# A change to a kernel

A Trainium2 kernel in Tile for eight cores. Each change is traced through the code before it is run; then its result is given, and at the end why.

## The inputs

From the reference program:

~~~python
D_MODEL = 1024
BATCH = 1
SEQ = 1024
DEPTH = 1
GRID_W = 64
D_CONV = 512
CONV_WIDTH = 31
N_HEADS = 8
HEAD_DIM = 64
D_ATTN = N_HEADS * HEAD_DIM
WIN_H_MAX = 8
WIN_W = 16
N_EXPERTS = 64
TOP_K = 8
N_GROUPS = 8
TOPK_GROUPS = 4
D_EXPERT = 256
D_SHARED = 256
ROUTE_SCALE = 2.5
DISPATCH_BLOCK = 128
EPS = 1e-6
SPLITS = (D_CONV, 2 * D_CONV, 2 * D_CONV + D_ATTN, 2 * D_CONV + 2 * D_ATTN,
          2 * D_CONV + 3 * D_ATTN, 2 * D_CONV + 3 * D_ATTN + D_MODEL)
D_IN = 2 * D_CONV + 3 * D_ATTN + 2 * D_MODEL
kernel_name = 'hybrid_conformer_natten_moe_block'
_drawn_inputs = setup_float32
def setup_float32(seed: int = 0) -> dict:
    key = jax.random.key(0)
    ks = jax.random.split(key, 24)
    L = DEPTH
    f32 = jnp.float32
    def nrm(k, shape, scale):
        return jax.random.normal(k, shape, f32) * scale
    return {
        'x': nrm(ks[0], (BATCH, SEQ, D_MODEL), 1.0),
        'norm_mix_g': 1.0 + nrm(ks[1], (L, D_MODEL), 0.02),
        'w_in': nrm(ks[2], (L, D_MODEL, D_IN), D_MODEL ** -0.5),
        'q_norm_g': 1.0 + nrm(ks[3], (L, HEAD_DIM), 0.02),
        'k_norm_g': 1.0 + nrm(ks[4], (L, HEAD_DIM), 0.02),
        'rpb': nrm(ks[5], (L, N_HEADS, 2 * WIN_H_MAX - 1, 2 * WIN_W - 1), 0.5),
        'conv_dw_w': nrm(ks[6], (L, CONV_WIDTH, 1, D_CONV), CONV_WIDTH ** -0.5),
        'conv_dw_b': nrm(ks[7], (L, D_CONV), 0.02),
        'conv_ln_g': 1.0 + nrm(ks[8], (L, D_CONV), 0.02),
        'conv_ln_b': nrm(ks[9], (L, D_CONV), 0.02),
        'w_conv_out': nrm(ks[10], (L, D_CONV, D_MODEL), D_CONV ** -0.5),
        'w_attn_out': nrm(ks[11], (L, D_ATTN, D_MODEL), D_ATTN ** -0.5),
        'w_o': nrm(ks[12], (L, D_MODEL, D_MODEL), D_MODEL ** -0.5),
        'norm_ffn_g': 1.0 + nrm(ks[13], (L, D_MODEL), 0.02),
        'w_router': nrm(ks[14], (L, D_MODEL, N_EXPERTS), D_MODEL ** -0.5),
        'router_bias': nrm(ks[15], (L, N_EXPERTS), 0.01),
        'w_exp_gate': nrm(ks[16], (L, N_EXPERTS, D_MODEL, D_EXPERT), D_MODEL ** -0.5),
        'w_exp_up': nrm(ks[17], (L, N_EXPERTS, D_MODEL, D_EXPERT), D_MODEL ** -0.5),
        'w_exp_down': nrm(ks[18], (L, N_EXPERTS, D_EXPERT, D_MODEL), D_EXPERT ** -0.5),
        'w_sh_gate': nrm(ks[19], (L, D_MODEL, D_SHARED), D_MODEL ** -0.5),
        'w_sh_up': nrm(ks[20], (L, D_MODEL, D_SHARED), D_MODEL ** -0.5),
        'w_sh_down': nrm(ks[21], (L, D_SHARED, D_MODEL), D_SHARED ** -0.5),
    }
def setup_float32(seed=0):
    import zlib
    import numpy as np
    out = dict(_drawn_inputs(seed))
    spreads = {}
    factors = {'q_norm_g': 2.783, 'k_norm_g': 2.877}
    for name, (base, spread) in spreads.items():
        noise = np.random.default_rng([zlib.crc32(name.encode()), seed]).standard_normal(out[name].shape)
        drawn = base * np.exp(spread * noise) if base else spread * noise
        out[name] = __import__('jax').numpy.asarray(drawn.astype(out[name].dtype))
    for name, factor in factors.items():
        out[name] = (out[name] * factor).astype(out[name].dtype)
    return out
def setup_inputs():
    return {k: jnp.asarray(v).astype(jnp.bfloat16) for k, v in setup_float32(0).items()}
~~~

## The kernel

This version passes the check below. Parts that the changes do not touch are left out, as marked.

~~~python
import numpy as np
import ml_dtypes
from concourse import bass, mybir
from concourse.replica_groups import get_cc_xor_peer_info
BF = mybir.dt.bfloat16
F16 = mybir.dt.float16
F32 = mybir.dt.float32
ALU = mybir.AluOpType
ACTF = mybir.ActivationFunctionType
AX = mybir.AxisListType
EPS = 1e-6
BIG = 1e30
C8 = ("core_a", "core_b", "hbm")
GROUP = [list(range(8))]
CAP = 32
FULL = CAP
LAST = 4
def input_shard_spec():
    return {
        "x": (None, C8, None),
        "rpb": (None, C8, None, None),
        "conv_dw_w": (None, None, None, C8),
        "conv_dw_b": (None, C8),
    }
def kernel(tc, ins, outs):
# ... lines 26 to 29 left out
    V, A, G = nc.vector, nc.scalar, nc.gpsimd
    def after(inst, earlier):
        tc.add_manual_dep(inst.ins, earlier.ins.name,
                          mybir.DependencyInfo(mybir.DependencyClass.Sync, mybir.DependencyReason.DATA), reason="order")
    flow = []
    DEPTH = 3
    def bulk(out, in_):
        i = ld(out=out, in_=in_)
        if len(flow) >= DEPTH:
            after(i, flow[-DEPTH])
        flow.append(i)
        return i
    def bulk_rows(dst, src, step=128):
        k = src.shape[0] // 128
        q = step // 128
        v = src.rearrange("(k p) f -> p k f", p=128)
        for i in range(0, k, q):
            bulk(dst[:, i:i + q], v[:, i:i + q])
    def hold(trigger):
        flow.extend([trigger] * DEPTH)
    def exchange(dst, src, stream, behind=None, **pat):
        with tc.collective(replica_groups=GROUP, shared_outs=[dst], sems=1, stream=stream) as cc:
            inc = cc.remote_dma_broadcast_einops(dst, src, remote_sem=cc.sems[0], **pat)
            trigger = cc.last_trigger
            if behind is not None:
                tc.add_manual_dep(trigger.ins, behind.ins.name,
                                  mybir.DependencyInfo(mybir.DependencyClass.NoSync, mybir.DependencyReason.DATA), reason="order")
            cc.wait_inc(cc.sems[0], inc, acquire=[dst])
            return trigger
    def gather(moves, own):
        sems = [(tc.alloc_semaphore(f"arrived{q}", fresh=True), tc.alloc_semaphore(f"sent{q}", fresh=True)) for q, _, _, _ in moves]
        def engines(peer):
            return bin(peer.peer_dma_mask).count("1")
        def peer_of(logical, rank, arm):
            return get_cc_xor_peer_info(logical, rank, node_id_4=arm.node_id_4)
# ... lines 65 to 82 left out
    with tc.sbuf_pool(name="persist", bufs=1) as pp:
# ... lines 84 to 86 left out
        def b1(shape, dt, name, slot=None):
            if slot is None:
                slot = order[turn[0] % len(order)]
                turn[0] += 1
            return ps.tile(shape, dt, name=name, tag=f"s{slot}", bufs=1)
        def b2(shape, dt, name):
            return ps.tile(shape, dt, name=name, tag="b2", bufs=2)
        lnd = pp.tile([128, 1], F32, name="lnd")
        xo = pp.tile([128, 1024], BF, name="xo")
        ld(out=xo[:], in_=ins["x"][0])
        gm1 = pp.tile([1, 1024], BF, name="gm1")
        expo = pp.tile([128, 8], F32, name="expo")
        V.memset(expo[:], -0.5)
        A.activation(lnd[:], expo[:, 0:1], ACTF.Square)
        lda = nc.scalar.dma_start
        def const(arr, dt, name):
            t = pp.tile(list(arr.shape), dt, name=name)
            src = nc.inline_tensor(arr, name=name + "_c")
            lda(out=t[:], in_=src[:, :])
            return t
# ... lines 107 to 110 left out
        c16 = const(np.concatenate([np.eye(128), np.tile(np.eye(32), (4, 1)), np.triu(np.ones((128, 128)), 1), shift,
                                    np.tile(np.arange(1, CAP + 1), (128, 1)), 2 * np.eye(128)], 1).astype(f16np), F16, "c16")
# ... lines 113 to 115 left out
        rpd = nc.dram_tensor("rpd", [17, 160], BF)
# ... lines 117 to 120 left out
        ones = pp.tile([128, 128], F16, name="ones")
        G.memset(ones[:], 1.0)
        wca = pp.tile([128, 8, 1024], BF, name="wca")
        wcv, wat = wca[:, 0:4], wca[:, 4:8]
        wo = pp.tile([128, 8, 1024], BF, name="wo")
        wsg = pp.tile([128, 8, 512], BF, name="wsg")
        wsd = pp.tile([128, 2, 1024], BF, name="wsd")
        wrt = pp.tile([128, 8, 64], BF, name="wrt")
        NPRE = 5
        weg = [pp.tile([128, 8, 512], BF, name=f"weg{e}") for e in range(NPRE)]
        wed = [pp.tile([128, 2, 1024], BF, name=f"wed{e}") for e in range(NPRE)]
        lnr = pp.tile([128, 2, 512], F16, name="lnr")
        gfb = pp.tile([128, 1024], BF, name="gfb")
        rbb = pp.tile([128, 64], BF, name="rbb")
        ctr = pp.tile([128, 8, 64], F16, name="ctr")
        atr = pp.tile([128, 8, 64], F16, name="atr")
        gr = pp.tile([128, 8, 256], F16, name="gr")
        z = pp.tile([128, 512], F16, name="z")
        zt = pp.tile([128, 512], F16, name="zt")
        zs = pp.tile([128, 512], F16, name="zs")
        cat = pp.tile([128, 8, 128], F16, name="cat")
        lnst = pp.tile([128, 16], F32, name="lnst")
        gh = pp.tile([128, 8], F32, name="gh")
        whl = lnr[:].rearrange("p i (k e) -> p i k e", e=64)
        with tc.manual_schedule(engines={mybir.EngineType.PE, mybir.EngineType.DVE, mybir.EngineType.Activation}):
            with tc.sbuf_pool(name="p1", bufs=1) as p1:
                wi = p1.tile([128, 8, 576], BF, name="wi")
                win = ins["w_in"][0].rearrange("(k p) f -> p k f", p=128)
                def wcols(parts):
                    return [ld(out=wi[:, :, off:off + width], in_=win[:, :, bass.ds(pid * width + base, width)])
                            for off, base, width in parts]
                wcols(((0, 1024, 64), (64, 1536, 64), (128, 2048, 64)))
                dwz = p1.tile([124, 2, 4, 32], BF, name="dwz")
# ... lines 154 to 157 left out
                cs = np.clip(cols - 8, 0, 48)
                inside = (cols[None, :] >= cs[:, None]) & (cols[None, :] < cs[:, None] + 16)
                msk = np.where(np.concatenate([inside, inside], 0), 0.0, BIG).astype(bf16np)
                flip = np.zeros((128, 128), np.float32)
                for i in range(64):
                    flip[63 - i, i] = flip[127 - i, 64 + i] = -1.0
                braw = p1.tile([128, 14, 64], BF, name="braw")
                junk = p1.tile([128, 512], F16, name="junk")
                junkv = p1.tile([128, 512], BF, name="junkv")
                ss = p1.tile([128, 2], F32, name="ss")
                A.activation(junk[:], xo[:, 0:512], ACTF.Square, scale=1.0 / 32, accum_out=ss[:, 0:1])
                V.tensor_tensor_reduce(out=junkv[:], in0=xo[:, 512:1024], in1=xo[:, 512:1024], scale=1.0 / 1024, scalar=0.0,
                                       op0=ALU.mult, op1=ALU.add, accum_out=ss[:, 1:2])
                rs = p1.tile([128, 1], F32, name="rs")
# ... lines 172 to 177 left out
                for i in range(2):
                    hx = p1.tile([128, 512], F16, name=f"hx{i}")
                    V.scalar_tensor_tensor(out=hx[:], in0=xo[:, i * 512:(i + 1) * 512], scalar=rs[:], in1=gmb[:, i],
                                           op0=ALU.mult, op1=ALU.mult)
                    hps = b1([128, 4, 128], F16, "hps", i)
                    for k in range(4):
                        nc.tensor.transpose(hps[:, k, :], hx[:, k * 128:(k + 1) * 128], id16)
                    hto = p1.tile([128, 512], F16, name=f"hto{i}")
                    A.copy(hto[:], hps[:].rearrange("p k t -> p (k t)"))
                    htos.append(hto)
                    hts.append(p1.tile([128, 8, 4, 128], F16, name=f"ht{i}"))
                hd = [t[:].rearrange("p r k t -> p r (k t)") for t in hts]
                with tc.collective(replica_groups=GROUP, shared_outs=hd, sems=2, stream="A") as cc:
# ... lines 191 to 199 left out
                def hcol(k, lo, hi):
                    return hts[k // 4][:, lo:hi, k % 4, :]
# ... lines 202 to 210 left out
                qg = p1.tile([64, 2], BF, name="qg")
                ld(out=qg[:, 0:1], in_=ins["q_norm_g"][0].unsqueeze(1))
                ld(out=qg[:, 1:2], in_=ins["k_norm_g"][0].unsqueeze(1))
                dwb0 = p1.tile([128, 2], BF, name="dwb0")
                for i in range(4):
                    ld(out=dwb0[i * 32:(i + 1) * 32, :], in_=ins["conv_dw_b"][0].rearrange("(g c) -> c g", g=2))
                qgf = p1.tile([64, 1], F32, name="qgf")
                dwb = p1.tile([128, 2], F32, name="dwb")
                def warm(n, ptile):
                    for _ in range(n):
                        mm(ptile[:, 0:512], lhsT=id16, rhs=xo[:, 0:512], start=True, stop=True)
                warm(13, b2([128, 512], F32, "warm"))
                for c in ((320, 2560, 128), (448, 3584, 128)):
# ... lines 224 to 228 left out
                lnb = p1.tile([128, 2, 512], BF, name="lnb")
                bulk(lnb[:, 0], ins["conv_ln_g"][0:1, :].to_broadcast([128, 512]))
                bulk(lnb[:, 1], ins["conv_ln_b"][0:1, :].to_broadcast([128, 512]))
                bulk_rows(wo, ins["w_o"][0])
                bulk(gfb[:], ins["norm_ffn_g"][0:1, :].to_broadcast([128, 1024]))
                bulk(rbb[:], ins["router_bias"][0:1, :].to_broadcast([128, 64]))
                bulk(wrt[:], ins["w_router"][0].rearrange("(k p) f -> p k f", p=128))
# ... lines 236 to 238 left out
                def expert_loads(g, d, first):
                    loads = []
                    for dst, name in ((g[:, :, 0:256], "w_exp_gate"), (g[:, :, 256:512], "w_exp_up")):
                        src = ins[name][0].rearrange("e (k p) f -> p e k f", p=128)
                        for k in (0, 4):
                            loads.append((dst[:, k:k + 4], src[:, bass.ds(first, 1), k:k + 4].rearrange("p e k f -> p (e k) f")))
                    src = ins["w_exp_down"][0].rearrange("e (k p) f -> p e k f", p=128)
                    for k in range(2):
                        loads.append((d[:, k:k + 1], src[:, bass.ds(first, 1), k:k + 1].rearrange("p e k f -> p (e k) f")))
                    return loads
                def load_expert(e):
                    for dst, src in expert_loads(weg[e], wed[e], pid * 8 + e):
                        bulk(dst, src)
                qkf = p1.tile([128, 8, 128], F32, name="qkf")
                qn = p1.tile([128, 8, 128], F16, name="qn")
                vt = p1.tile([128, 8, 64], F16, name="vt")
                qT = p1.tile([64, 1024], F16, name="qT")
                kT = p1.tile([64, 1024], F16, name="kT")
                qss = p1.tile([128, 16], F32, name="qss")
                qrs = p1.tile([128, 16], F32, name="qrs")
                wtab = p1.tile([128, 2, 36], F16, name="wtab")
                diag = p1.tile([128, 72, 32], F16, name="diag")
# ... lines 261 to 263 left out
                def proj_qk(i, ks):
                    for t in range(i * 4, i * 4 + 4):
                        for k in ks:
                            mm(qk[i][:, t % 4 * 2:t % 4 * 2 + 2, :].rearrange("p a b -> p (a b)"), lhsT=hcol(k, t, t + 1), rhs=wi[:, k, 0:128],
                               start=(k == 0 and t % 4 == 0), stop=(k == 7 and t % 4 == 3), skip_group_check=True)
                def proj_v(ks):
                    for t in range(8):
                        for k in ks:
                            mm(vps[:, t, :], lhsT=hcol(k, t, t + 1), rhs=wi[:, k, 128:192],
                               start=(k == 0 and t == 0), stop=(k == 7 and t == 7), skip_group_check=True)
                def make_diag(g):
                    V.tensor_tensor(out=diag[:, g * 36:g * 36 + 36], in0=i32.unsqueeze(1).to_broadcast([128, 36, 32]),
                                    in1=wtab[:, g].unsqueeze(2).to_broadcast([128, 36, 32]), op=ALU.mult)
                for kh in range(2):
# ... lines 278 to 281 left out
                    if kh == 0:
                        for g in range(2):
                            mm(wps[:, g * 36:g * 36 + 36], lhsT=dwz[:, g].rearrange("p a b -> p (a b)"), rhs=sh16[0:124, :], start=g == 0,
                               stop=g == 1, skip_group_check=True)
                        V.tensor_scalar(wtab[:].rearrange("p g j -> p (g j)"), wps[:], 0.5, None, op0=ALU.mult)
                        make_diag(0)
                u = p1.tile([128, 2, 264], F16, name="u")
                V.memset(u[:, :, 0:4], 0.0)
                V.memset(u[:, :, 260:264], 0.0)
                uu = p1.tile([64, 1024], F16, name="uu")
                bt = p1.tile([128, 14, 64], BF, name="bt")
                bi = p1.tile([128, 9, 64], BF, name="bi")
                def square_qk(i):
                    A.activation(qkf[:, i * 4:i * 4 + 4, :].rearrange("p a b -> p (a b)"), qk[i][:].rearrange("p a b -> p (a b)"),
                                 ACTF.Square, scale=0.125)
                def rms_qk(i):
                    s8 = slice(i * 8, i * 8 + 8)
                    V.tensor_reduce(out=qss[:, s8], in_=qkf[:, i * 4:i * 4 + 4, :].rearrange("p a (b d) -> p (a b) d", d=64),
                                    axis=AX.X, op=ALU.add)
                    V.tensor_scalar(qss[:, s8], qss[:, s8], EPS, None, op0=ALU.add)
                    G.tensor_tensor(out=qrs[:, s8], in0=qss[:, s8], in1=expo[:, 0:8], op=ALU.pow)
                def norm_qk(i):
                    V.tensor_tensor(out=qn[:, i * 4:i * 4 + 4, :].rearrange("p a (b d) -> p (a b) d", d=64), in0=qk[i][:],
                                    in1=qrs[:, i * 8:i * 8 + 8].unsqueeze(2).to_broadcast([128, 8, 64]), op=ALU.mult)
                def transpose_qk(i):
                    tps = b1([128, 4, 128], F16, "tps", 3)
                    for t in range(4):
                        nc.tensor.transpose(tps[:, t, :], qn[:, i * 4 + t, :], id16)
                    cl = slice(i * 512, i * 512 + 512)
                    A.activation(qT[:, cl], tps[0:64].rearrange("p a b -> p (a b)"), ACTF.Copy, scale=qgf[:])
                    V.tensor_copy(kT[:, cl], tps[64:128].rearrange("p a b -> p (a b)"))
                aps = {}
                def proj_conv(h, ks):
                    if h not in aps:
                        aps[h] = b1([128, 512], F32, f"aps{h}", 1 + h)
                    for k in ks:
                        mm(aps[h][:], lhsT=wi[:, k, 192:320], rhs=hcol(k, h * 4, h * 4 + 4), start=k == 0, stop=k == 7)
                ths = {}
                def gate_conv(h):
                    ths[h] = p1.tile([64, 512], F16, name="th", bufs=2)
                    A.activation(ths[h][:], aps[h][64:128], ACTF.Tanh, scale=0.5)
                def gated(h):
                    V.scalar_tensor_tensor(out=uu[:, h * 512:(h + 1) * 512], in0=ths[h][:], scalar=1.0, in1=aps[h][0:64],
                                           op0=ALU.add, op1=ALU.mult)
                def phases(g):
                    for p in range(4):
                        V.tensor_copy(u[p * 32:(p + 1) * 32, g, 4:260], uu[g * 32:g * 32 + 32, bass.ds(p, 256, step=4)])
                def conv(g):
                    for j in range(9):
                        mm(cps[:, g * 256:(g + 1) * 256], lhsT=diag[:, g * 36 + j * 4:g * 36 + j * 4 + 4, :].rearrange("p q c -> p (q c)"),
                           rhs=u[:, g, j:j + 256], start=(g == 0 and j == 0), stop=(g == 1 and j == 8), skip_group_check=True)
                square_qk(0)
                A.copy(vt[:], vps[:])
                square_qk(1)
                rms_qk(0)
# ... lines 337 to 353 left out
                oa = p1.tile([128, 8, 64], F16, name="oa")
                blk = {}
                def rows(b):
                    if b < 2:
                        return 0, 8, bt[:, 6 - 2 * b:14 - 2 * b, :]
                    if b < 6:
                        return 2 * b - 4, 9, bi[:]
                    return 8, 8, bt[:, 14 - 2 * b:22 - 2 * b, :]
                def att_scores(b):
                    r0, nr, bias = rows(b)
                    n = nr * 64
                    sps = b2([128, 1024], F32, "sps")
                    mm(sps[:, 0:512], lhsT=qT[:, b * 128:(b + 1) * 128], rhs=kT[:, r0 * 64:r0 * 64 + 512], start=True, stop=True)
                    if nr == 9:
                        mm(sps[:, 512:576], lhsT=qT[:, b * 128:(b + 1) * 128], rhs=kT[:, r0 * 64 + 512:r0 * 64 + 576], start=True, stop=True)
                    blk[b] = sps
                def att_exp(b):
                    r0, nr, bias = rows(b)
                    n, sps = nr * 64, blk[b]
                    sm = p1.tile([128, 576], F32, name="sm", bufs=2)
                    mn = p1.tile([128, 1], F32, name="mn", bufs=2)
                    V.tensor_tensor_reduce(out=sm[:, 0:n], in0=sps[:, 0:n], in1=bias.rearrange("p a b -> p (a b)"), scale=1.0, scalar=3e38,
                                           op0=ALU.add, op1=ALU.min, accum_out=mn[:])
                    pe = p1.tile([128, 576], F16, name="pe", bufs=3)
                    sume = p1.tile([128, 1], F32, name="sume", bufs=3)
                    A.activation(pe[:, 0:n], sm[:, 0:n], ACTF.Exp, scale=-1.0, bias=mn[:], accum_out=sume[:])
                    blk[b] = (pe, sume)
                def att_transpose(b):
# ... lines 382 to 388 left out
                    pT = p1.tile([128, 5, 128], F16, name="pT", bufs=2)
# ... lines 390 to 392 left out
                    rec = p1.tile([128, 1], F32, name="rec", bufs=2)
                    V.reciprocal(rec[:], sume[:])
                    blk[b] = (pT, rec)
                def att_out(b):
                    r0, nr, _ = rows(b)
                    pT, rec = blk[b]
                    ops = b1([128, 64], F32, "ops")
                    for i in range(4):
                        mm(ops[:], lhsT=pT[:, i, :], rhs=vt[:, r0 // 2 + i, :], start=i == 0, stop=(i == 3 and nr == 8))
                    if nr == 9:
                        mm(ops[:], lhsT=pT[0:64, 4, :], rhs=vt[0:64, r0 // 2 + 4, :], start=False, stop=True)
                    A.activation(oa[:, b, :], ops[:], ACTF.Copy, scale=rec[:])
                gt = p1.tile([128, 8, 2, 128], F16, name="gt")
                gates = [(m, h, k) for m in range(2) for h in range(2) for k in range(8)]
                gtile = {}
                def gate_steps(n):
                    for m, h, k in gates[:n]:
                        if k == 0:
                            gtile[0] = b1([128, 512], F32, "gps", 0)
                        gps = gtile[0]
                        mm(gps[:], lhsT=wi[:, k, 320 + m * 128:448 + m * 128], rhs=hcol(k, h * 4, h * 4 + 4),
                           start=k == 0, stop=k == 7)
                        if k == 7:
                            A.activation(gt[:, h * 4:(h + 1) * 4, m, :], gps[:].rearrange("p (a b) -> p a b", a=4), ACTF.Tanh, scale=0.5)
                    del gates[:n]
                cv = p1.tile([64, 1024], F16, name="cv")
                cvp = p1.tile([128, 2, 256], F16, name="cvp")
                def conv_phases(g):
                    for p in range(4):
                        (G if g == 0 else V).tensor_copy(cv[g * 32:(g + 1) * 32, bass.ds(3 - p, 256, step=4)], cvp[p * 32:(p + 1) * 32, g])
# ... lines 423 to 433 left out
                gate_steps(8)
                cps = None
                c2 = ctr[:].rearrange("p r f -> p (r f)")
                for b in range(8):
# ... lines 438 to 444 left out
                    if b == 1:
# ... lines 446 to 448 left out
                        for g in range(2):
                            A.activation(cvp[:, g], cps[:, g * 256:(g + 1) * 256], ACTF.Identity, bias=dwb[:, g:g + 1])
                        conv_phases(0)
                        conv_phases(1)
# ... lines 453 to 455 left out
                    if b == 2:
# ... lines 457 to 459 left out
                        ct = p1.tile([128, 8, 64], F16, name="ct")
                        V.tensor_copy(ct[:], ctp[:])
                        exchange(ctr[:], ct[:], "A", rearrange="R p S f -> S p R f")
                    if b == 4:
                        V.tensor_scalar(lnr[:], lnb[:], 0.5, None, op0=ALU.mult)
                        V.bn_stats(lnst[:, 0:6], c2)
                        V.bn_aggr(lnst[:, 8:10], lnst[:, 0:6])
                        V.tensor_scalar(lnst[:, 10:11], lnst[:, 9:10], EPS, None, op0=ALU.add)
                        lnp = G.tensor_tensor(out=lnst[:, 11:12], in0=lnst[:, 10:11], in1=expo[:, 0:1], op=ALU.pow)
                    if b == 5:
                        V.tensor_scalar(z[:], c2, lnst[:, 8:9], lnst[:, 11:12], op0=ALU.subtract, op1=ALU.mult)
                        V.tensor_tensor(out=z[:], in0=z[:], in1=lnr[:, 0], op=ALU.mult)
                        V.tensor_tensor(out=z[:], in0=z[:], in1=lnr[:, 1], op=ALU.add)
                        A.activation(zt[:], z[:], ACTF.Tanh)
                    if b == 6:
                        V.scalar_tensor_tensor(out=zs[:], in0=zt[:], scalar=1.0, in1=z[:], op0=ALU.add, op1=ALU.mult)
# ... lines 476 to 485 left out
                wg = p1.tile([128, 8, 64], F32, name="wg")
                gps2 = b1([128, 8], F32, "gps2")
                for k in range(8):
                    mm(gps2[:, k:k + 1], lhsT=gfb[0:1, k * 128:(k + 1) * 128], rhs=ones[0:1, 0:1], start=k == 0, stop=k == 7,
                       skip_group_check=True)
                V.tensor_scalar(gh[:], gps2[:], 0.5, None, op0=ALU.mult)
                V.tensor_tensor(out=wg[:], in0=wrt[:], in1=gh[:].unsqueeze(2).to_broadcast([128, 8, 64]), op=ALU.mult)
                V.tensor_copy(whl[:, 0], wg[:])
                V.tensor_tensor(out=whl[:, 1], in0=wg[:], in1=whl[:, 0], op=ALU.subtract)
            with tc.sbuf_pool(name="p2", bufs=1, reuse_waits="tile") as p2:
                weg.append(p2.tile([128, 8, 512], BF, name="weg5"))
                wed.append(p2.tile([128, 2, 1024], BF, name="wed5"))
# ... lines 498 to 509 left out
                for hf in range(2):
                    t1 = p2.tile([128, 4, 128], F16, name=f"t1{hf}")
# ... lines 512 to 515 left out
                for k in range(4):
                    nc.tensor.transpose(p5[:, k, :], a2[:, k * 128:(k + 1) * 128], id16)
                A.copy(cat[:, 4:8, :], p5[:])
                xT1 = b2([128, 4, 128], F32, "xT1")
                xT2 = b2([128, 2, 128], F32, "xT2")
                xT3 = b1([128, 2, 128], F32, "xT3", 0)
                def xT(c, w=1):
                    if c >= 6:
                        return xT3[:, c - 6:c - 6 + w, :]
                    if c >= 4:
                        return xT2[:, c - 4:c - 4 + w, :]
                    return xT1[:, c:c + w, :]
                for c in range(8):
                    mm(xT(c)[:, 0], lhsT=xo[:, c * 128:(c + 1) * 128], rhs=twoI, start=c in (0, 4, 6), stop=False, skip_group_check=True)
                mT = p2.tile([128, 8, 128], F16, name="mT")
                for hf in range(2):
# ... lines 532 to 536 left out
                    t2 = p2.tile([128, 4, 128], F16, name="t2", bufs=2)
                    V.scalar_tensor_tensor(out=t2[:], in0=gr[:, hf * 4:hf * 4 + 4, 128:256], scalar=1.0, in1=ya[:], op0=ALU.add, op1=ALU.mult)
                    V.tensor_tensor(out=mT[:, hf * 4:hf * 4 + 4, :], in0=t1s[hf][:], in1=t2[:], op=ALU.add)
                i64f = p2.tile([128, 64], F32, name="i64f")
                G.iota(i64f[:], pattern=[[1, 64]], base=0, channel_multiplier=0, allow_small_or_imprecise_dtypes=True)
                rbh = p2.tile([128, 64], F32, name="rbh")
                V.tensor_scalar(rbh[:], rbb[:], 0.5, None, op0=ALU.add)
                x2 = p2.tile([128, 1024], F32, name="x2")
                h2 = p2.tile([128, 1024], BF, name="h2")
                x2T = cat
                h2T = p2.tile([128, 8, 128], F16, name="h2T")
                sq = p2.tile([128, 8, 128], BF, name="sq")
                lps = b1([128, 64], F32, "lps")
                ssp = b1([128, 1], F32, "ssp")
                def mix(cs, js):
                    for j in js:
                        for c in cs:
                            mm(xT(c)[:, 0], lhsT=wo[:, j, c * 128:(c + 1) * 128], rhs=mT[:, j, :], start=False, stop=j == 7,
                               skip_group_check=True)
                def piece(cs):
                    c = slice(cs[0], cs[-1] + 1)
                    A.activation(sq[:, c, :], xT(cs[0], len(cs)), ACTF.Square, scale=0.5)
                    V.tensor_scalar(x2T[:, c, :], xT(cs[0], len(cs)), 0.5, None, op0=ALU.mult)
                def logits(cs):
                    for c in cs:
                        mm(ssp[:], lhsT=sq[:, c, :], rhs=ones[:, 0:1], start=c == 0, stop=c == 7, skip_group_check=True)
                    for c in cs:
                        for i in range(2):
                            mm(lps[:], lhsT=x2T[:, c, :], rhs=whl[:, i, c, :], start=c == 0 and i == 0, stop=c == 7 and i == 1, skip_group_check=True)
                xps = [b2([128, 512], F32, f"xps{n}") for n in range(2)]
                rows2 = [(n, j) for n in range(2) for j in range(-1, 8)]
                def token_rows(count):
                    for n, j in rows2[:count]:
                        hs = slice(n * 512, (n + 1) * 512)
                        mm(xps[n][:], lhsT=twoI if j < 0 else mT[:, j, :], rhs=xo[:, hs] if j < 0 else wo[:, j, hs], start=j < 0, stop=j == 7)
                        if j == 7 and n == 0:
                            A.activation(x2[:, hs], xps[n][:], ACTF.Copy, scale=0.5)
                    del rows2[:count]
                mix(range(4), range(4))
                mix(range(4), range(4, 8))
                piece(range(4))
                mix(range(4, 6), range(8))
                piece(range(4, 6))
                mix(range(6, 8), range(8))
                piece(range(6, 8))
                logits(range(4))
                logits(range(4, 6))
                token_rows(1)
                logits(range(6, 8))
                s1 = p2.tile([128, 1], F32, name="s1")
                V.tensor_scalar(s1[:], ssp[:], 1.0 / 1024, EPS, op0=ALU.mult, op1=ALU.add)
                r2 = p2.tile([128, 1], F32, name="r2")
                pw = G.tensor_tensor(out=r2[:], in0=s1[:], in1=expo[:, 0:1], op=ALU.pow)
                r2h = p2.tile([128, 1], F32, name="r2h")
                ph = G.tensor_scalar(r2h[:], r2[:], 0.5, None, op0=ALU.mult)
                sc = p2.tile([128, 64], F32, name="sc")
                A.activation(sc[:], lps[:], ACTF.Tanh, scale=r2[:])
                hg = G.tensor_tensor(out=h2T[:], in0=x2T[:], in1=gh[:].unsqueeze(2).to_broadcast([128, 8, 128]), op=ALU.mult)
                tc.add_manual_dep(hg.ins, ph.ins.name,
                                  mybir.DependencyInfo(mybir.DependencyClass.NoSync, mybir.DependencyReason.DATA), reason="order")
                token_rows(12)
                A.activation(x2[:, 512:1024], gfb[:, 0:512], ACTF.Copy, scale=r2[:])
                G.tensor_tensor(out=h2[:, 0:512], in0=x2[:, 0:512], in1=x2[:, 512:1024], op=ALU.mult)
                bs = p2.tile([128, 64], F32, name="bs")
                V.scalar_tensor_tensor(out=bs[:], in0=sc[:], scalar=0.5, in1=rbh[:], op0=ALU.mult, op1=ALU.add)
                m8 = p2.tile([128, 8, 8], F32, name="m8")
                for g in range(8):
                    V.max(out=m8[:, g, :], in_=bs[:, g * 8:(g + 1) * 8])
                gs = p2.tile([128, 8], F32, name="gs")
                V.tensor_tensor(out=gs[:], in0=m8[:, :, 0], in1=m8[:, :, 1], op=ALU.add)
                g8 = p2.tile([128, 8], F32, name="g8")
                V.max(out=g8[:], in_=gs[:])
                V.tensor_scalar(gs[:], gs[:], g8[:, 3:4], -BIG, op0=ALU.is_lt, op1=ALU.mult)
                V.tensor_tensor(out=bs[:].rearrange("p (g e) -> p g e", g=8), in0=bs[:].rearrange("p (g e) -> p g e", g=8),
                                in1=gs[:].unsqueeze(2).to_broadcast([128, 8, 8]), op=ALU.add)
                V.max(out=g8[:], in_=bs[:])
                sel = p2.tile([128, 64], F16, name="sel")
                V.tensor_scalar(sel[:], bs[:], g8[:, 7:8], None, op0=ALU.is_ge)
                pos = b1([128, 2, 64], F32, "pos")
                mm(pos[:, 0], lhsT=tri, rhs=sel[:], start=True, stop=True)
                mm(pos[:, 1], lhsT=ones[:], rhs=sel[:], start=True, stop=True)
                token_rows(8)
                pm1 = p2.tile([128, 64], F16, name="pm1")
                V.scalar_tensor_tensor(out=pm1[:], in0=pos[:, 0], scalar=1.0, in1=sel[:], op0=ALU.add, op1=ALU.mult)
                psa_pool.__exit__(None, None, None)
                psb_pool = tc.psum_pool(name="psb", bufs=1, reuse_waits="tile")
                ps2 = psb_pool.__enter__()
                def bm(shape, dt, name):
                    return ps2.tile(shape, dt, name=name, tag="m", bufs=4)
                acc = [ps2.tile([128, 512], F32, name=f"acc{n}") for n in range(2)]
                gp, up = (ps2.tile([128, 2, 256], F32, name=n) for n in ("gp", "up"))
                xrs = [p2.tile([128, 8, 8, CAP], BF, name=f"xr{i}")[:] for i in range(2)]
                xrs.append(wca[:, 6:8].rearrange("p a f -> p (a f)").rearrange("p (r k a) -> p r k a", r=8, k=8))
                yrs = [p2.tile([128, 2, 1024], F16, name=f"yr{i}")[:] for i in range(2)]
                yrs.append(gr[:].rearrange("p r f -> p (r f)").rearrange("p (b f) -> p b f", b=2))
                pm3 = pm1[:].rearrange("p (s e) -> p s e", s=8)
                state, ohs = {}, {}
                def onehot(e):
                    oh = p2.tile([128, 8, CAP], BF, name="oh", bufs=3)
                    V.tensor_tensor(out=oh[:], in0=iot.unsqueeze(1).to_broadcast([128, 8, CAP]),
                                    in1=pm3[:, :, e:e + 1].to_broadcast([128, 8, CAP]), op=ALU.is_equal)
                    ohs[e] = oh
                def dispatch(e):
                    oh = ohs[e]
                    xs = p2.tile([128, 8, 8, CAP], BF, name="xs", bufs=2)
                    for k2 in range(4):
                        xp = bm([128, 2, 256], F32, "xp")
                        for i in range(2):
                            k = k2 * 2 + i
                            mm(xp[:, i, :], lhsT=h2[:, k * 128:(k + 1) * 128], rhs=oh[:].rearrange("p s a -> p (s a)"), start=True, stop=True)
                        dst = xs[:, :, k2 * 2:k2 * 2 + 2, :].rearrange("p s k a -> p k s a")
                        src = xp[:].rearrange("p k (s a) -> p k s a", s=8)
                        if k2 % 2 == 0:
                            A.copy(dst, src)
                        else:
                            V.tensor_copy(dst, src)
                    xr = xrs[e % 3]
                    t = exchange(xr.rearrange("p r k a -> p r (k a)"), xs[:].rearrange("p s k a -> p s (k a)"), "A",
                                 rearrange="R p S f -> S p R f")
                    state[e] = [xr]
                    return t
                def weigh(e):
                    woh = p2.tile([128, 8, CAP], F16, name="woh", bufs=2)
                    V.tensor_tensor(out=woh[:], in0=ohs[e][:], in1=wt3[:, :, e:e + 1].to_broadcast([128, 8, CAP]), op=ALU.mult)
                    ohs[e] = woh
                def weigh_t(e):
                    wps2 = bm([128, 2, 128], F16, "wps2")
                    for b in range(2):
                        nc.tensor.transpose(wps2[:, b, :], ohs[e][:].rearrange("p s (a b) -> p b (s a)", b=2)[:, b, :], id16)
                    woT = p2.tile([128, 2, 128], F16, name="woT", bufs=4)
                    A.copy(woT[:], wps2[:])
                    state[e].append(woT)
                def shapes(e):
                    return [nc.tensor.shape_register(4 + (e % 2) * 2 + i) for i in range(2)]
                def set_shapes(e):
                    ne = nc.tensor.value_load(most[0:1, e:e + 1], min_val=1, max_val=CAP)
                    nc.tensor.move_shape(shapes(e), [[(1, ne), (8 * CAP, 8)], [(1, ne), (CAP, 8)]])
                def expert_up(e):
                    xr = state[e][0]
                    rin, rout = shapes(e)
                    for t, c in ((gp, 0), (up, 256)):
                        for f in range(2):
                            o = t[:, f, :].rearrange("p (s a) -> p s a", a=CAP).shape_from_register(rout)
# ... lines 680 to 682 left out
                    th = p2.tile([128, 2, 256], F16, name="eth", bufs=2)
                    A.activation(th[:], gp[:], ACTF.Tanh, scale=0.5)
                    sg = p2.tile([128, 2, 256], F32, name="esg", bufs=2)
                    V.scalar_tensor_tensor(out=sg[:], in0=th[:], scalar=1.0, in1=gp[:], op0=ALU.add, op1=ALU.mult)
                    ac = p2.tile([128, 2, 8, CAP], F16, name="eac", bufs=4)
                    V.tensor_tensor(out=ac[:].rearrange("p f s a -> p f (s a)"), in0=sg[:], in1=up[:], op=ALU.mult)
                    state[e].append(ac)
                def expert_down(e, behind):
                    ac = state[e][1]
                    av = ac[:].rearrange("p f s (a b) -> p f b (s a)", b=2)
                    y = p2.tile([128, 2, 1024], F16, name="y", bufs=2)
                    yr = yrs[e % 3]
                    for b in range(2):
                        for n in range(2):
                            yp = bm([128, 512], F32, "yp")
                            for f in range(2):
                                mm(yp[:], lhsT=av[:, f, b, :], rhs=wed[e][:, f, n * 512:(n + 1) * 512], start=f == 0, stop=f == 1)
                            if n == 0:
                                A.copy(y[:, b, 0:512], yp[:])
                            else:
                                V.tensor_copy(y[:, b, 512:1024], yp[:])
                    exchange(yr, y[:], "B", behind, rearrange="R (S a) b f -> S (R a) b f")
                    state[e].append(yr)
                def combine(e):
                    woT, yr = state[e][2], state[e][3]
                    for n in range(2):
                        for b in range(2):
                            mm(acc[n][:], lhsT=woT[:, b, :], rhs=yr[:, b, n * 512:(n + 1) * 512], start=False, stop=False,
                               skip_group_check=True)
                cov = p2.tile([128, 64], F32, name="cov")
                over = p2.tile([128, 1], F32, name="over")
                overi = p2.tile([128, 1], mybir.dt.int32, name="overi")
                V.scalar_tensor_tensor(out=cov[:], in0=pos[:, 1], scalar=float(FULL), in1=ones[:, 0:64], op0=ALU.is_gt, op1=ALU.mult, accum_out=over[:])
                onehot(0)
                V.scalar_tensor_tensor(out=h2[:, 512:1024], in0=xps[1][:], scalar=r2h[:], in1=gfb[:, 512:1024], op0=ALU.mult, op1=ALU.mult)
                A.activation(x2[:, 512:1024], xps[1][:], ACTF.Copy, scale=0.5)
                cnt = p2.tile([128, 64], F32, name="cnt")
                A.copy(cnt[:], pos[:, 1])
                cntr = p2.tile([128, 8, 8], F32, name="cntr")
                exchange(cntr[:], cnt[:].rearrange("p (s e) -> p s e", s=8), "C", rearrange="R p S f -> S p R f")
                V.tensor_copy(overi[:, 0:1], over[:])
                most = p2.tile([128, 8], mybir.dt.int32, name="most")
                onehot(1)
                for t in (gp, up):
                    A.activation(t[:].rearrange("p a b -> p (a b)"), xo[:, 0:512], ACTF.Copy, scale=0.0)
                dispatch(0)
                mostf = p2.tile([128, 8], F32, name="mostf")
                V.tensor_reduce(mostf[:], cntr[:].rearrange("p r e -> p e r"), axis=AX.X, op=ALU.max)
                V.tensor_scalar(most[:], mostf[:], 1.0, float(CAP), op0=ALU.max, op1=ALU.min)
                wsum = p2.tile([128, 1], F32, name="wsum")
                wt = p2.tile([128, 64], F32, name="wt")
                V.tensor_scalar(sc[:], sc[:], 0.5, 0.5, op0=ALU.mult, op1=ALU.add)
                V.scalar_tensor_tensor(out=wt[:], in0=sel[:], scalar=1.0, in1=sc[:], op0=ALU.mult, op1=ALU.mult, accum_out=wsum[:])
                V.reciprocal(wsum[:], wsum[:])
                wt16 = p2.tile([128, 64], F16, name="wt16")
                V.tensor_scalar(wt16[:], wt[:], wsum[:], 1.25, op0=ALU.mult, op1=ALU.mult)
                hr2 = p2.tile([128, 1], F32, name="hr2")
                V.scalar_tensor_tensor(out=hr2[:], in0=r2[:], scalar=2.0, in1=r2[:], op0=ALU.mult, op1=ALU.mult)
                wt3 = wt16[:].rearrange("p (s e) -> p s e", s=8)
                trig = dispatch(1)
                sgu = bm([128, 512], F32, "sgu")
                for k in range(8):
                    mm(sgu[:], lhsT=h2T[:, k, :], rhs=wsg[:, k, :], start=k == 0, stop=k == 7)
                onehot(2)
                set_shapes(0)
                sth = p2.tile([128, 256], F16, name="sth")
                sg = p2.tile([128, 256], F32, name="sg")
                sact = p2.tile([128, 256], F16, name="sact")
                sT = p2.tile([128, 2, 128], F16, name="sT")
                flag = nc.values_load(overi[0:1, 0:1], min_val=0, max_val=64)
                with tc.If(flag > 0):
                    wov = p2.tile([128, 64], F32, name="wov")
                    V.scalar_tensor_tensor(out=wov[:], in0=pm1[:], scalar=float(FULL), in1=wt16[:], op0=ALU.is_gt, op1=ALU.mult)
                    jo = p2.tile([128, 64], F32, name="jo")
                    mx = p2.tile([128, 8], F32, name="mx")
                    ix = p2.tile([128, 8], mybir.dt.uint32, name="ix")
                    ixf = p2.tile([128, 1], F32, name="ixf")
                    wcol = p2.tile([128, 1], F32, name="wcol")
                    with tc.For_i(0, flag, 1):
                        V.max(out=mx[:], in_=cov[:])
                        V.max_index(out=ix[:], in_max=mx[:], in_values=cov[:])
                        V.tensor_copy(ixf[:], ix[:, 0:1])
                        V.tensor_scalar(jo[:], i64f[:], ixf[:], None, op0=ALU.is_equal)
                        which = nc.sync.value_load(ix[0:1, 0:1], min_val=0, max_val=63)
                        og, od_ = weg[3], wed[3]
                        for dst, src in expert_loads(og, od_, which):
                            ld(out=dst, in_=src)
                        V.scalar_tensor_tensor(out=cov[:], in0=jo[:], scalar=0.5, in1=cov[:], op0=ALU.is_lt, op1=ALU.mult)
                        V.scalar_tensor_tensor(out=jo[:], in0=jo[:], scalar=2.0, in1=wov[:], op0=ALU.mult, op1=ALU.mult, accum_out=wcol[:])
                        ogu = gp[:].rearrange("p a b -> p (a b)")
                        for k in range(8):
                            mm(ogu, lhsT=h2T[:, k, :], rhs=og[:, k, :], start=k == 0, stop=k == 7)
                        A.activation(sth[:], ogu[:, 0:256], ACTF.Tanh, scale=r2[:])
                        V.scalar_tensor_tensor(out=sg[:], in0=sth[:], scalar=1.0, in1=ogu[:, 0:256], op0=ALU.add, op1=ALU.mult)
                        V.scalar_tensor_tensor(out=sact[:], in0=sg[:], scalar=hr2[:], in1=ogu[:, 256:512], op0=ALU.mult, op1=ALU.mult)
# ... lines 778 to 781 left out
                        for n in range(2):
# ... lines 783 to 785 left out
                            hs = slice(n * 512, (n + 1) * 512)
                            V.scalar_tensor_tensor(out=x2[:, hs], in0=oy[:], scalar=wcol[:], in1=x2[:, hs], op0=ALU.mult, op1=ALU.add)
                hold(trig)
                for e in range(3, 8):
                    load_expert(e)
                A.activation(sth[:], sgu[:, 0:256], ACTF.Tanh, scale=r2[:])
                V.scalar_tensor_tensor(out=sg[:], in0=sth[:], scalar=1.0, in1=sgu[:, 0:256], op0=ALU.add, op1=ALU.mult)
                V.scalar_tensor_tensor(out=sact[:], in0=sg[:], scalar=hr2[:], in1=sgu[:, 256:512], op0=ALU.mult, op1=ALU.mult)
                weigh(0)
                for e in range(LAST):
                    expert_up(e)
                    set_shapes(e + 1)
                    if e == 0:
# ... lines 799 to 801 left out
                        V.tensor_copy(sT[:], stp[:])
                    trig = dispatch(e + 2)
                    if e == 0:
                        for f in range(2):
# ... lines 806 to 816 left out
                for e in fin:
# ... lines 818 to 820 left out
                    if e + 2 < 8:
                        dispatch(e + 2)
                    if e < 7:
                        weigh(e + 1)
# ... lines 825 to 831 left out
                for q in range(4):
                    o = (q % 2) * ne * 512
                    ylast.append(weg[1 + q // 2][:].rearrange("p a f -> p (a f)")[:, o:o + ne * 512].rearrange("p (g f) -> p g f", f=256))
                    yrlast.append(weg[3 + q // 2][:].rearrange("p a f -> p (a f)")[:, o:o + ne * 512].rearrange("p (g f) -> p g f", f=256))
                    outp.append(gfb[:, q * 256:(q + 1) * 256])
                def down_piece(q, part=range(ne)):
                    for i in part:
# ... lines 839 to 844 left out
                        if (q * ne + i) % 2 == 0:
                            A.copy(ylast[q][:, i * 2:i * 2 + 2], yp[:])
                        else:
                            V.tensor_copy(ylast[q][:, i * 2:i * 2 + 2], yp[:])
                    if part[-1] == ne - 1:
                        exchange(yrlast[q], ylast[q], "ABDE"[q], rearrange="R (S a) g f -> S (R a) g f")
                def combine_piece(q):
                    n, lo = q // 2, (q % 2) * 256
                    for i, e in enumerate(fin):
                        for b in range(2):
                            mm(acc[n][:, lo:lo + 256], lhsT=state[e][2][:, b, :], rhs=yrlast[q][:, i * 2 + b, :], start=False,
                               stop=e == 7 and b == 1, skip_group_check=True)
                    V.tensor_tensor(out=outp[q], in0=acc[n][:, lo:lo + 256], in1=x2[:, q * 256:(q + 1) * 256], op=ALU.add)
                od = outs[0][0].rearrange("(r p) f -> p r f", p=128)
                late = [wsd, wed[0], wed[1], wsg]
                def place(q):
                    return late[q][:].rearrange("p a f -> p (a f)")[:, 0:2048].rearrange("p (r f) -> p r f", r=8)
                def send_out(*qs):
                    gather([(q, place(q), outp[q], late[q]) for q in qs], gfb)
                    for q in qs:
                        ld(out=od[:, 0, q * 256:(q + 1) * 256], in_=outp[q])
                        ld(out=od[:, 1:8, q * 256:(q + 1) * 256], in_=place(q)[:, 1:8])
# ... lines 867 to 875 left out
                send_out(2, 3)
                psb_pool.__exit__(None, None, None)
~~~

## The check

Each version is built for the chip and then run in the instruction-level simulator with its race detector on. The run must end, and the outputs must be finite and agree with the reference within bounds. A version can fail by a data race, a semaphore race, a deadlock, NaN or inf, wrong values, a read of memory that it has not written, or a refusal by the build. The simulator fills memory that was never written with NaN and refuses most reads of bytes that still belong to an earlier tile. Tile gives a tile its slot at its first write; tiles of one tag take their slots in the order in which the code first writes them, while other ready work may be reordered; a deadlock over slots is found when the kernel is built.

## Change 1, to the kernel above

~~~diff
--- before.py
+++ after.py
@@ -594,8 +594,8 @@
                 hg = G.tensor_tensor(out=h2T[:], in0=x2T[:], in1=gh[:].unsqueeze(2).to_broadcast([128, 8, 128]), op=ALU.mult)
                 tc.add_manual_dep(hg.ins, ph.ins.name,
                                   mybir.DependencyInfo(mybir.DependencyClass.NoSync, mybir.DependencyReason.DATA), reason="order")
+                A.activation(x2[:, 512:1024], gfb[:, 0:512], ACTF.Copy, scale=r2[:])
                 token_rows(12)
-                A.activation(x2[:, 512:1024], gfb[:, 0:512], ACTF.Copy, scale=r2[:])
                 G.tensor_tensor(out=h2[:, 0:512], in0=x2[:, 0:512], in1=x2[:, 512:1024], op=ALU.mult)
                 bs = p2.tile([128, 64], F32, name="bs")
                 V.scalar_tensor_tensor(out=bs[:], in0=sc[:], scalar=0.5, in1=rbh[:], op0=ALU.mult, op1=ALU.add)
@@ -615,6 +615,8 @@
                 pos = b1([128, 2, 64], F32, "pos")
                 mm(pos[:, 0], lhsT=tri, rhs=sel[:], start=True, stop=True)
                 mm(pos[:, 1], lhsT=ones[:], rhs=sel[:], start=True, stop=True)
+                cnt = p2.tile([128, 64], F32, name="cnt")
+                A.copy(cnt[:], pos[:, 1])
                 token_rows(8)
                 pm1 = p2.tile([128, 64], F16, name="pm1")
                 V.scalar_tensor_tensor(out=pm1[:], in0=pos[:, 0], scalar=1.0, in1=sel[:], op0=ALU.add, op1=ALU.mult)
@@ -636,7 +638,7 @@
                     V.tensor_tensor(out=oh[:], in0=iot.unsqueeze(1).to_broadcast([128, 8, CAP]),
                                     in1=pm3[:, :, e:e + 1].to_broadcast([128, 8, CAP]), op=ALU.is_equal)
                     ohs[e] = oh
-                def dispatch(e):
+                def dispatch(e, also=None):
                     oh = ohs[e]
                     xs = p2.tile([128, 8, 8, CAP], BF, name="xs", bufs=2)
                     for k2 in range(4):
@@ -650,6 +652,8 @@
                             A.copy(dst, src)
                         else:
                             V.tensor_copy(dst, src)
+                        if also is not None and k2 == 0:
+                            also()
                     xr = xrs[e % 3]
                     t = exchange(xr.rearrange("p r k a -> p r (k a)"), xs[:].rearrange("p s k a -> p s (k a)"), "A",
                                  rearrange="R p S f -> S p R f")
@@ -715,17 +719,12 @@
                 V.scalar_tensor_tensor(out=cov[:], in0=pos[:, 1], scalar=float(FULL), in1=ones[:, 0:64], op0=ALU.is_gt, op1=ALU.mult, accum_out=over[:])
                 onehot(0)
                 V.scalar_tensor_tensor(out=h2[:, 512:1024], in0=xps[1][:], scalar=r2h[:], in1=gfb[:, 512:1024], op0=ALU.mult, op1=ALU.mult)
-                A.activation(x2[:, 512:1024], xps[1][:], ACTF.Copy, scale=0.5)
-                cnt = p2.tile([128, 64], F32, name="cnt")
-                A.copy(cnt[:], pos[:, 1])
                 cntr = p2.tile([128, 8, 8], F32, name="cntr")
                 exchange(cntr[:], cnt[:].rearrange("p (s e) -> p s e", s=8), "C", rearrange="R p S f -> S p R f")
                 V.tensor_copy(overi[:, 0:1], over[:])
                 most = p2.tile([128, 8], mybir.dt.int32, name="most")
                 onehot(1)
-                for t in (gp, up):
-                    A.activation(t[:].rearrange("p a b -> p (a b)"), xo[:, 0:512], ACTF.Copy, scale=0.0)
-                dispatch(0)
+                dispatch(0, lambda: A.activation(x2[:, 512:1024], xps[1][:], ACTF.Copy, scale=0.5))
                 mostf = p2.tile([128, 8], F32, name="mostf")
                 V.tensor_reduce(mostf[:], cntr[:].rearrange("p r e -> p e r"), axis=AX.X, op=ALU.max)
                 V.tensor_scalar(most[:], mostf[:], 1.0, float(CAP), op0=ALU.max, op1=ALU.min)
@@ -740,6 +739,8 @@
                 V.scalar_tensor_tensor(out=hr2[:], in0=r2[:], scalar=2.0, in1=r2[:], op0=ALU.mult, op1=ALU.mult)
                 wt3 = wt16[:].rearrange("p (s e) -> p s e", s=8)
                 trig = dispatch(1)
+                for t in (gp, up):
+                    A.activation(t[:].rearrange("p a b -> p (a b)"), xo[:, 0:512], ACTF.Copy, scale=0.0)
                 sgu = bm([128, 512], F32, "sgu")
                 for k in range(8):
                     mm(sgu[:], lhsT=h2T[:, k, :], rhs=wsg[:, k, :], start=k == 0, stop=k == 7)
~~~

### Trace

1. The hunks, in order.
 - Hunk 1: the ACT write of scratch `x2[:, 512:1024]` moves ahead of `token_rows(12)`.
 - Hunk 2: `cnt` (p2, 256 bytes per partition) and its ACT copy of `pos[:, 1]` move up to just after the `pos` matmuls.
 - Hunks 3 and 4: `dispatch` gains `also`, called after the k2 = 0 copy.
 - Hunk 5: the final ACT write of `x2[:, 512:1024]` from `xps[1]` moves into that call; the old `cnt` lines and the `gp`/`up` zeroing leave.
 - Hunk 6: the zeroing returns after `dispatch(1)`.

2. Scratch. One `token_rows` call has run: (0,-1). The next 12 are (0,0) to (0,7) and (1,-1) to (1,2), with an ACT write of `x2[:, 0:512]` at (0,7). The scratch write now precedes that one on ACT. It reads `gfb[:, 0:512]` and `r2`, and `r2` was already needed by the earlier `sc` activation. The two writes cover disjoint columns. The reader `G.tensor_tensor(out=h2[:, 0:512], ...)` still follows both in the code. Could anything overwrite the scratch before that read? The next writer is the `also` call, later in the trace, and Tile orders it behind the Pool read. Closed.

3. `cnt`. The new copy stands after `mm(pos[:, 1], ...)`, which writes all 64 columns with start and stop. Does ACT collide on the bank with VectorE reading `pos[:, 0]` for `pm1`? The Trainium skill's PSUM page makes two different engines on one bank and quadrant a collision, reads included. Both accesses are to the one tile `pos`, and Tile serializes same-bank accesses of two engines within a tensor. `token_rows(8)` writes `xps[1]`, another live tile and so another bank. The exchange "C" reads `cnt` afterwards under the same name. Closed.

4. `token_rows(8)` takes the remaining entries, but 18 - 1 - 12 = 5, so the slice finishes (1,3) to (1,7). `xps[1]` is complete there, before `dispatch(0)`. The `also` call reads 512 finished columns; ACT may read PSUM and write F32 to SBUF.

5. Final `x2`. After k2 = 0 ACT runs `A.copy(dst, src)`, then `also()`. It waits for the Pool read of the scratch. That Pool op produces `h2[:, 0:512]`, which the k2 = 0 matmuls (columns 0 to 255) already need. No circle arises through SBUF. Later readers of `x2` (the overflow loop, `combine_piece`) come after the call. Closed on data.

6. Is there a circle through PSUM slots? `psa_pool.__exit__` comes before the last readers of `xps[1]`, so a psb tile over that bank waits for the release of `xps[1]`. ACT is in manual order: copy of the k2 = 0 `xp`, then the `xps[1]` read. If the first `xp` landed on the bank of `xps[1]`, its matmul would wait for an ACT read that stands behind the copy of its own result. That would be a deadlock. If k2 = 1, 2 or 3 landed there, the matmul would wait for the `also` read, which needs only k2 = 0, and the chain would run.

7. Which bank is it? psb is `m` with four banks, `acc0`, `acc1`, `gp` and `up`: eight in all. psa has tag "b2" with two slots of two banks (from `sps`), plus the one-bank tags. The one-bank `xps[1]` can lie under only one psb bank, and only one of eight is the first `xp`. The opening lines of psa, its slot order and several tiles are left out, so the rotation of `b2` cannot be counted. The coincidence is unproved.

8. The zeroing. Can `gp` or `up` over `xps[1]` block? The zeroing now stands on ACT behind the `also` read, so the release precedes it. Does anyone touch `gp` or `up` earlier? The first users are `ogu` inside the If and `expert_up(0)`, both later in the code. `dispatch(0)` and `dispatch(1)` write only `m` tiles. `expert_up` writes a register-given part of `gp` and `up`, and its activations read all columns; the zeros are still written before that, by ACT in F32 from the finite `xo` with scale 0.0. Closed.

9. `m` rotation. `dispatch(0)` fills four slots and `dispatch(1)` refills them after the copies by ACT and VectorE; `sgu` is the ninth. No `m` copy waits on `gp` or `up`. VectorE before `dispatch(0)` runs `cov`, `onehot(0)`, the second half of `h2`, `overi` and `onehot(1)`; none needs the moved ACT read. Closed. `dispatch(1)` and later pass `also=None`.

10. Weighing. Values, coverage and hazards close. The riskiest new access is the `xps[1]` read behind the first `xp` copy. Its only open failure is a build-time slot deadlock needing one particular bank coincidence; `also is not None and k2 == 0` puts the read before any other `xp` copy, leaving only that first tile exposed. The forecast is a pass, with deadlock as the remaining risk.

Verdict before the run: it passes the check (chance of passing: 69 in 100).

### Result

The version deadlocked.

~~~text
concourse.bass_interp.DeadlockException: Deadlock detected!
Core 0, ins I-1091, BassTilePoolBoundary (release boundary of pool psa) from kernel.py::623 deadlocked waiting for instruction I-1124, InstActivation from kernel.py::727 to complete in instruction I-1091
Core 0, ins I-1091, BassTilePoolBoundary (release boundary of pool psa) from kernel.py::623 deadlocked waiting for instruction I-3973, BassTileRelease from test.py::544 to start in instruction I-1091
Core 0, ins I-1092, BassTilePoolBoundary (alloc boundary of pool psb) from kernel.py::625 deadlocked waiting for instruction I-1091, BassTilePoolBoundary (release boundary of pool psa) from kernel.py::623 to start in instruction I-1092
Core 0, ins I-1121, InstMatmult from kernel.py::648 deadlocked waiting for instruction I-1092, BassTilePoolBoundary (alloc boundary of pool psb) from kernel.py::625 to complete in instruction I-1121
Core 0, ins I-1122, InstMatmult from kernel.py::648 deadlocked waiting for instruction I-1092, BassTilePoolBoundary (alloc boundary of pool psb) from kernel.py::625 to complete in instruction I-1122
Core 0, ins I-1122, InstMatmult from kernel.py::648 deadlocked waiting for instruction I-1121, InstMatmult from kernel.py::648 to start in instruction I-1122
Core 0, ins I-1123, InstTensorCopy from kernel.py::652 deadlocked waiting for instruction I-1122, InstMatmult from kernel.py::648 to complete in instruction I-1123
Core 0, ins I-1123, InstTensorCopy from kernel.py::652 deadlocked waiting for instruction I-1121, InstMatmult from kernel.py::648 to complete in instruction I-1123
Core 0, ins I-1123, InstTensorCopy from kernel.py::652 deadlocked waiting for instruction I-1092, BassTilePoolBoundary 
~~~

## Trying a fix

Step 6 found this circle. I-1124 is the `also` read of `xps[1]`, behind the k2 = 0 `A.copy` I-1123; that waits for I-1121 and I-1122, held through I-1092 by psa's release I-1091, which waits for I-1124. The read must precede every `xp` copy.

~~~diff
--- before.py
+++ after.py
@@ -641,4 +641,6 @@
                 def dispatch(e, also=None):
                     oh = ohs[e]
+                    if also is not None:
+                        also()
                     xs = p2.tile([128, 8, 8, CAP], BF, name="xs", bufs=2)
                     for k2 in range(4):
@@ -653,6 +655,4 @@
                         else:
                             V.tensor_copy(dst, src)
-                        if also is not None and k2 == 0:
-                            also()
                     xr = xrs[e % 3]
                     t = exchange(xr.rearrange("p r k a -> p r (k a)"), xs[:].rearrange("p s k a -> p s (k a)"), "A",
~~~

The read of `xps[1]` now precedes the first psb matmul in the code and every `xp` copy on ACT. It needs only the finished `token_rows` matmuls and the Pool read of the scratch, neither of which uses psb, so psa can be released. The early `cnt` copy and the late zeroing stay. No tile or space is added. The remaining risk is a second fault around the moved zeroing, hidden by the deadlock; it weighs little. Chance of passing: 90 in 100.

The patched version passed the check.

The run confirms that this order passes; it was not run on a chip. The patch cures the fault but gives up putting the final `x2` read behind the first copy; the other moves stay, none tested alone. "needs only the finished `token_rows` matmuls and the Pool read" leaves out VectorE's earlier read of `xps[1]`, same bank, other engine. A plain read before `dispatch(0)` would serve too.

## Why change 1 failed

The deciding rule comes from the message: here a first `psb` matmul waits for a boundary that covers the unfinished reads of `psa`, so step 6's condition on the bank falls away. The link from I-1124 back to I-1123 is not in the printed part of the message; it follows from the code, where `tc.manual_schedule` keeps ACT in program order. Before the change, the read of `xps[1]` stood on ACT ahead of the `gp` and `up` zeroing and of `dispatch(0)`, so nothing that needed `psb` stood in front of it.

On a chip. The build stops while the instructions are being ordered, so no program exists and nothing reaches a chip.

The trace in hindsight. Step 6 drew the right circle but made it depend on a coincidence: "If the first `xp` landed on the bank of `xps[1]`". It assumed, unchecked, that a `psb` tile waits only for the tile whose bank it takes. Step 7's "one of eight" is therefore no estimate of the risk, and step 6's claim that the chain would run for other banks is false under that boundary.

The printed order was enough to raise the alarm: the exit of `psa`, then a `psb` matmul, then its ACT copy, then ACT's read of a `psa` tile. `reuse_waits="tile"` was no proof of independent waits.

Step 9 is right that the VectorE work it lists does not need the moved read, but the first `m` matmul does, through the boundary. Step 10's "needing one particular bank coincidence" and "leaving only that first tile exposed" rest on the same per-bank assumption.

To carry over. When a change delays a use of a tile that stands in the code after its pool's exit, check that nothing which that use must wait for, such as an earlier instruction on its in-order engine, needs a tile of the successor pool, directly or through other instructions. Unless the pool boundary is known to wait per bank, take every tile of the successor pool as waiting for that use; the odds of a shared bank do not clear the circle.
